# Two-block transformer with differential, retention, latent and position-biased attention and FFNs

A Trainium2 kernel in Tile, and a series of changes to it. Each change is traced through the code, then its result is given.

The kernel runs two transformer blocks on 256 tokens of width 1024. Weights stream in as pieces, are split into a high and a low `F32R` part, and each weight product is three matmuls into PSUM banks. Attention heads, norms and other side work are Python generators: `step` resumes every generator in `self.active` once, in launch order, between the weight units. Generators share the banks B01, B2 and B3 through `want` and `held`, and share SBUF tiles through deques such as `Lfree`, `pfree`, `ffree` and `rfree`. Tile adds the waits between engines from the order in which the instructions are traced, and gives rotating tiles such as tag `jk` a slot at their first write.

## The inputs

The reference program's inputs, by name, type and shape:

~~~text
x: float32 [1, 256, 1024]
p: float32 [1, 1, 256, 256]
g_mix: float32 [1, 1024]
w_in: float32 [1, 1024, 8192]
lam_q1: float32 [1, 64]
lam_k1: float32 [1, 64]
lam_q2: float32 [1, 64]
lam_k2: float32 [1, 64]
g_diff_sub: float32 [1, 128]
g_ret_sub: float32 [1, 4, 256]
w_branch_diff: float32 [1, 1024, 1024]
w_branch_ret: float32 [1, 1024, 1024]
w_out: float32 [1, 1024, 1024]
g_mlp: float32 [1, 1024]
w_ff1: float32 [1, 1024, 4096]
w_ff2: float32 [1, 4096, 1024]
g_ple: float32 [1, 1024]
w_ple_gate: float32 [1, 1024, 1024]
w_ple: float32 [1, 256, 1024]
g_final: float32 [1024]
positions_2: int32 [1, 256]
ffn1_norm_2: float32 [1, 1024]
ffn1_w_gate_2: float32 [1, 1024, 2816]
ffn1_w_up_2: float32 [1, 1024, 2816]
ffn1_w_down_2: float32 [1, 2816, 1024]
mix_norm_2: float32 [1, 1024]
w_in_2: float32 [1, 1024, 2208]
mla_q_norm_2: float32 [1, 384]
mla_w_uq_2: float32 [1, 384, 768]
mla_kv_norm_2: float32 [1, 256]
mla_w_ukv_2: float32 [1, 256, 1024]
w_out_2: float32 [1, 1024, 1024]
ffn2_norm_2: float32 [1, 1024]
ffn2_w_gate_2: float32 [1, 1024, 2816]
ffn2_w_up_2: float32 [1, 1024, 2816]
ffn2_w_down_2: float32 [1, 2816, 1024]
final_norm_2: float32 [1024]
~~~

## The kernel

This version passes the check below. Parts that the changes do not touch are left out, as marked.

~~~python
import math
from collections import deque
from contextlib import ExitStack
import numpy as np
import concourse.bacc as bacc
import concourse.bass as bass
import concourse.tile as tile
from concourse import mybir
from concourse.bass_utils import run_bass_kernel_spmd
F32 = mybir.dt.float32
F32R = mybir.dt.float32r
I32 = mybir.dt.int32
AF = mybir.ActivationFunctionType
OP = mybir.AluOpType
AX = mybir.AxisListType
S = 256
D = 1024
EPS = 1e-6
BIG = 1e32
LAM_INIT = 0.8 - 0.6 * math.exp(0.0)
SLOPES = [2.0 ** -(h + 1) for h in range(8)]
MLA_SCALE = 96.0 ** -0.5
RET_SCALE = 128.0 ** -0.5
N_RAW = 3
N_HL = 5
N_R = 12
L_PLE = 2
L_MIX = 3
L_FFN = 3
Y1 = 0
Y2 = 2
Y3 = 1
N_WARM = 6
N_L = 4
N_P = 2
N_F = 10
class Pair:
    def __init__(self, hi, lo):
        self.hi, self.lo = hi, lo
class Banks:
    def __init__(self, ps, name):
        self.tiles = [ps.tile([128, 512], F32, name=f"{name}_{b}") for b in range(2)]
    def __getitem__(self, key):
        return self.tiles[key[1]][(key[0],) + key[2:]]
class Net:
    def __init__(self, nc, tc, ctx, I, out):
        self.nc, self.tc, self.I, self.out = nc, tc, I, out
        self.sb = ctx.enter_context(tc.tile_pool(name="sb", bufs=1))
        self.tmp = ctx.enter_context(tc.tile_pool(name="tmp", bufs=2))
        self.ps = ctx.enter_context(tc.tile_pool(name="ps", bufs=1, space=bass.MemoryType.PSUM))
        ctx.enter_context(tc.manual_schedule())
        self.raw = [self.sb.tile([128, 2048], F32, name=f"raw{i}") for i in range(N_RAW)]
        self.wh = [self.sb.tile([128, 1024], F32R, name=f"wh{i}") for i in range(N_HL)]
        self.wl = [self.sb.tile([128, 1024], F32R, name=f"wl{i}") for i in range(N_HL)]
        self.rfree = deque(self.sb.tile([128, 1024], F32R, name=f"r{i}") for i in range(N_R))
        self.ffree = deque(self.sb.tile([128, 1024], F32, name=f"f{i}") for i in range(N_F))
        self.G = [Banks(self.ps, f"g{i}") for i in range(2)]
        self.B01 = Banks(self.ps, "b01")
        self.B2 = self.ps.tile([128, 512], F32, name="b2")
        self.B3 = self.ps.tile([128, 512], F32, name="b3")
        self.ng = 0
        self.nsmall = 0
        self.pieces = []
        self.units = []
        self.queue = deque()
        self.active = []
        self.wait = 0
        self.held = set()
        self.Lfree = deque(self.sb.tile([128, 2, 384], F32, name=f"L{i}") for i in range(N_L))
        self.pfree = deque(self.sb.tile([128, 2, 384], F32, name=f"pT{i}") for i in range(N_P))
    def R(self):
        self.minr = min(getattr(self, "minr", 99), len(self.rfree) - 1)
        return self.rfree.popleft()
    def Fs(self):
        self.minf = min(getattr(self, "minf", 99), len(self.ffree) - 1)
        return self.ffree.popleft()
    def freeR(self, *ts):
        self.rfree.extend(ts)
    def freeF(self, *ts):
        self.ffree.extend(ts)
    def small(self, n, dt=F32):
        self.nsmall += 1
        return self.sb.tile([128, n], dt, name=f"sm{self.nsmall}")
    def few(self, n, dt=F32):
        return self.tmp.tile([128, 8], dt, name="few", tag="few", bufs=96)[:, :n]
    def pair(self, n):
        hs = [self.R() for _ in range((n + 3) // 4)]
        ls = [self.R() for _ in range((n + 3) // 4)]
        p = Pair([hs[t // 4][:, t % 4 * 256:t % 4 * 256 + 256] for t in range(n)],
                 [ls[t // 4][:, t % 4 * 256:t % 4 * 256 + 256] for t in range(n)])
        p.slots = hs + ls
        p.hs, p.ls = hs, ls
        return p
    def mm(self, out, a, b, start, stop):
        self.nc.tensor.matmul(out, a, b, start=start, stop=stop, skip_group_check=True)
    def mm3(self, out, ah, al, bh, bl, start, stop):
        self.mm(out, ah, bh, start, False)
        self.mm(out, ah, bl, False, False)
        self.mm(out, al, bh, False, stop)
    def tr(self, out, a, n=128):
        self.nc.tensor.transpose(out, a, self.ident[:n, :n])
    def act(self, out, a, f=AF.Copy, **k):
        self.nc.scalar.activation(out, a, f, **k)
    def tt(self, out, a, b, op):
        self.nc.vector.tensor_tensor(out, a, b, op=op)
    def ts(self, out, a, s1, s2, op0, op1=None):
        if op1 is None:
            self.nc.vector.tensor_scalar(out, a, s1, None, op0=op0)
        else:
            self.nc.vector.tensor_scalar(out, a, s1, s2, op0=op0, op1=op1)
    def stt(self, out, a, s, b, op0, op1):
        self.nc.vector.scalar_tensor_tensor(out, a, s, b, op0=op0, op1=op1)
    def sub_hi(self, lo, z, hi):
        self.tt(lo, z, hi.bitcast(F32), OP.subtract)
# ... lines 115 to 138 left out
    def piece(self, parts, units):
        p = len(self.pieces)
        self.pieces.append(parts)
        for i, (off, size, u) in enumerate(units):
            u["piece"], u["off"], u["size"] = p, off, size
            u["last"] = i == len(units) - 1
            self.units.append(u)
    def dma_piece(self, p, part=None):
        if p >= len(self.pieces):
# ... lines 148 to 153 left out
    def wsrc(self, j):
        u = self.units[j]
        n = u["size"]
        return (self.raw[u["piece"] % N_RAW][:, u["off"]:u["off"] + n],
                self.wh[j % N_HL][:, :n], self.wl[j % N_HL][:, :n])
    def split_hi(self, upto):
        while self.nhi <= min(upto, len(self.units) - 1):
            src, hi, _ = self.wsrc(self.nhi)
            self.act(hi, src)
            self.nhi += 1
# ... lines 164 to 172 left out
    def wap(w, r0, nk, c0, n):
        return w[r0:r0 + 128 * nk, c0:c0 + n].rearrange("(k p) n -> p k n", p=128)
    def unit(self, pe, pre=None, post=None):
        return {"pe": pe, "pre": pre, "post": post}
    def run_units(self):
        held = deque()
        for i, u in enumerate(self.units):
            self.at = i
# ... lines 181 to 189 left out
            if u["post"]:
                held.append(u["post"])
            while held and (self.xstat or not getattr(held[0], "scaled", False)):
                held.popleft()()
    def launch(self, gen, gap=1, when=None):
        self.queue.append((gen, gap, when, self.at + 2))
    def step(self):
        for g in list(self.active):
            try:
                next(g)
            except StopIteration:
                self.active.remove(g)
        self.wait -= 1
        while self.queue and self.wait <= 0:
# ... lines 204 to 208 left out
            next(gen)
            self.active.append(gen)
    def now(self, gen):
        self.active.append(gen)
    def want(self, *banks):
        while self.held & set(banks):
            yield
    def get(self, free):
        while not free:
            yield
        return free.popleft()
# ... lines 220 to 248 left out
    def gemm(self, w, act, c0, kind, post, kts=range(8), r0=0, pre=None, n=512, scaled=False, per=None, halves=False):
        kts = list(kts)
        st = {}
        def begin():
            if pre:
                pre()
            st["g"] = self.G[self.ng % 2]
            self.ng += 1
        def outs():
            g = st["g"]
            if kind == "ws":
                return [g[:, t // 2, t % 2 * 256:t % 2 * 256 + 256] for t in range(4)]
            return [g[:, b, :n] for b in range(2)]
        def end():
            post(st["g"])
        end.scaled = scaled
        if halves:
            for h in range(2):
                def outs2(h=h):
                    return [st["g"][:, h, t * 256:t * 256 + 256] for t in range(2)]
                def end2(h=h):
                    post(st["g"], h)
                end2.scaled = scaled
                us = []
                for i in range(2):
                    f = self.ws_pe(outs2, act, kts[4 * i:4 * i + 4], i == 0, i == 1, 256)
                    us.append((1024 * i, 1024, self.unit(f, begin if h == i == 0 else None, end2 if i else None)))
                self.piece([(self.wap(w, r0 + 128 * kts[0], 8, c0 + 256 * h, 256), 0, 8, 256, 0, 256)], us)
            return
        per = per or (2 if n > 256 else 4)
        units = []
        for i in range(0, len(kts), per):
            ks = kts[i:i + per]
            first, last = i == 0, i + per >= len(kts)
            f = (self.ws_pe(outs, act, ks, first, last) if kind == "ws"
                 else self.as_pe(outs, act, ks, n, first, last))
            units.append((ks, self.unit(f, begin if first else None, end if last else None)))
        for i in range(0, len(units), 2):
            two = units[i:i + 2]
            ks = [k for u in two for k in u[0]]
            us, off = [], 0
            for kk, u in two:
                us.append((off, len(kk) * n, u))
                off += len(kk) * n
            self.piece([(self.wap(w, r0 + 128 * ks[0], len(ks), c0, n), 0, len(ks), n, 0, n)], us)
    def prologue(self):
        nc, sb, I = self.nc, self.sb, self.I
        x = I["x"]
        xt = [self.Fs(), self.Fs()]
        def load_x(h):
            for b in range(2):
                c = slice(h * 512, h * 512 + 512)
                nc.sync.dma_start(xt[b][:, c], x[0, b * 128:b * 128 + 128, c])
# ... lines 302 to 305 left out
        rows0 = sb.tile([8, 128], F32, name="rows0")
        rows = sb.tile([62, 128], F32, name="rows")
        def load_gain(name, n, dst):
            nc.sync.dma_start(dst, bass.AP(tensor=I[name].tensor, offset=I[name].offset, ap=[[128, n], [1, 128]]))
# ... lines 310 to 325 left out
        self.ones = sb.tile([128, 128], F32, name="ones")
        nc.gpsimd.memset(self.ones, 1.0)
        self.ident = sb.tile([128, 128], F32, name="ident")
# ... lines 329 to 331 left out
        self.g = sb.tile([128, 70], F32, name="gains")
        self.rb = sb.tile([128, 256], F32, name="rb")
        self.rb1 = sb.tile([128, 256], F32, name="rb1")
        self.diag = sb.tile([128, 2, 128], F32, name="diag")
        self.acc = [sb.tile([128, 256], F32, name=f"acc{i}") for i in range(2)]
# ... lines 337 to 340 left out
        gm = self.gc("g_mix")
        banks = [self.B01[:, 0], self.B01[:, 1], self.B2, self.B3] + [self.G[1][:, i % 2, i // 2 * 256:] for i in range(4)]
        def warm(n):
            for _ in range(n):
                self.mm(self.G[0][:, 0, 0:128], self.ones, self.ones, True, True)
        def transposes(ts):
            for t in ts:
                for b in range(2):
                    self.tr(banks[t][:, b * 128:b * 128 + 128], xt[b][:, t * 128:t * 128 + 128])
        warm(4)
        transposes(range(2))
        nc.tensor.transpose(self.B3[:, 504:512], rows0, self.ident[:8, :8])
        self.act(self.g[:, 0:8], self.B3[:, 504:512])
        transposes(range(2, 4))
        transposes(range(4, 8))
        warm(N_WARM)
        self.nhi = self.nlo = 0
        for t in range(8):
# ... lines 359 to 364 left out
        def stats():
            yield
            for i in range(2):
                x1 = self.xT[1].rearrange("p (a b c) -> p a b c", b=2, c=256)[:, :, i, :]
                self.act(x1, self.G[1][:, i].rearrange("p (a c) -> p a c", c=256))
            junk = self.Fs()
            ss, ms = self.few(2), self.few(2)
            self.act(junk, xt[0], AF.Square, accum_out=ss[:, 0:1])
            yield
            self.act(junk, xt[1], AF.Square, accum_out=ss[:, 1:2])
            yield
            self.ts(ms, ss, 1.0 / D, EPS, OP.mult, OP.add)
            self.rsqrt(ms, 2, self.r)
            self.make_diag()
            self.freeF(junk, *xt)
            for t in range(4):
                self.act(self.xtile(t), banks[t][:, 0:256])
# ... lines 382 to 386 left out
            yield
            nc.tensor.transpose(self.B2[:, 0:62], rows, self.ident[:62, :62])
            self.act(self.g[:, 8:70], self.B2[:, 0:62])
            yield
            yield from self.rest_of_prologue()
        self.xstat = False
        self.now(stats())
    def gc(self, name):
        r0 = self.gcol[name][0]
        return lambda t: self.g[:, r0 + t:r0 + t + 1]
    def rest_of_prologue(self):
        nc, sb, I = self.nc, self.sb, self.I
        s1, s2 = self.Fs(), self.Fs()
        self.dm = sb.tile([128, 384], F32, name="dm")
# ... lines 401 to 409 left out
        self.pt = sb.tile([128, 2, 256], F32, name="p_tok")
# ... lines 411 to 423 left out
        self.tt(lp, lv[:, 0::2, :], lv[:, 1::2, :], OP.mult)
        nc.vector.tensor_reduce(ls, lp, axis=AX.X, op=OP.add)
        le = self.few(2)
        self.act(le, ls, AF.Exp)
# ... lines 428 to 436 left out
        self.decay = sb.tile([128, 4, 384], F32, name="decay")
# ... lines 438 to 441 left out
    def positions(self):
        nc, sb = self.nc, self.sb
        f = self.Fs()
        posr, pk, neg = f.bitcast(I32)[:, 0:256], f[:, 256:512], f[:, 512:896]
        posc, pq = self.few(2, I32), self.small(2)
        P = self.I["positions_2"]
# ... lines 448 to 451 left out
        yield
        nc.vector.tensor_copy(pq, posc)
        nc.vector.tensor_copy(pk, posr)
        self.dm2, self.mask = self.decay[:, 0, :], self.decay[:, 1, :]
        for c, k, b in ((slice(0, 128), slice(0, 128), 0), (slice(128, 384), slice(0, 256), 1)):
# ... lines 457 to 477 left out
        self.CC = sb.tile([128, 2, 32], F32, name="rope_cos")
        self.SS = sb.tile([128, 2, 32], F32, name="rope_sin")
# ... lines 480 to 487 left out
    def causal(self, t, fill):
        for c in (slice(0, 128), slice(256, 384)):
            self.nc.gpsimd.affine_select(t[:, c], t[:, c], pattern=[[-1, 128]], compare_op=OP.is_ge, fill=fill,
                                         base=0, channel_multiplier=1)
    def make_diag(self, r=None):
        r = self.r if r is None else r
        for b in range(2):
            self.ts(self.diag[:, b, :], self.ident, r[:, b:b + 1], None, OP.mult)
    def bcast(self, rb):
        self.mm(self.B3[:, 256:512], self.ones, self.diag.rearrange("p a b -> p (a b)"), True, True)
        self.act(rb, self.B3[:, 256:512])
    def mean_sq(self, a, o):
        for b in range(2):
            self.mm(o[:, b:b + 1], a[:, b * 128:b * 128 + 128], self.mean_col, True, True)
# ... lines 502 to 520 left out
    def add_up(self, a, cs):
        for i, c in enumerate(cs[1:]):
            self.nc.gpsimd.tensor_tensor(a, a if i else cs[0], c, op=OP.add)
    def chain(self, ts, weighted=False, late=2):
# ... lines 525 to 527 left out
        for _ in range(late):
            yield
        yield from self.want("B3")
        o, ms = self.B3[:, 0:4], self.few(4)
        for i in range(2 if weighted else 1):
            self.mean_sq(self.acc[i], o[:, 2 * i:2 * i + 2])
# ... lines 534 to 541 left out
        yield
        yield from self.want("B3")
        self.bcast(self.rb)
        self.xstat = True
        if weighted:
            self.make_diag(self.r1)
            yield
            yield
            yield from self.want("B3")
            self.bcast(self.rb1)
            gf = self.gc("g_final")
# ... lines 553 to 558 left out
    def xtile(self, t):
        return self.xT[t // 4][:, t % 4 * 256:t % 4 * 256 + 256]
# ... lines 561 to 574 left out
    def group_tiles(c, h=None):
        return range(4 * c, 4 * c + 4) if h is None else range(4 * c + 2 * h, 4 * c + 2 * h + 2)
    def drop_x(self):
        if self.xn.slots:
            self.freeR(*self.xn.slots)
            self.xn.slots = []
    def lo_x(self, t, g):
        self.stt(self.nx.lo[t], self.xtile(t), g(t), self.nx.hi[t].bitcast(F32), OP.mult, OP.subtract)
    def rb2(self, rb=None):
        rb = self.rb if rb is None else rb
        return rb[:, None, :].to_broadcast([128, 2, 256])
    @staticmethod
    def v2(ap):
        return ap.rearrange("p (a b) -> p a b", b=256)
    def split2(self, zs, hi, lo):
        for _ in self.split2_later(zs, hi, lo):
            pass
# ... lines 592 to 607 left out
    def ev_tok(self, g, f=AF.Copy):
        s = self.Fs()
        for b in range(2):
            self.act(s[:, b * 512:b * 512 + 512], g[:, b], f, scale=self.r[:, b:b + 1])
        return s
    def block1_mix(self):
        w = self.I["w_in"][0]
        X = lambda: self.xn
        self.qa, self.ka, self.va = {}, {}, {}
        def qk(dst, key, c0, scale=None):
            def post(g):
                dst[key] = self.ev_rows(g, scale)
            self.gemm(w, X, c0, "ws", post, scaled=True)
        def vv(dst, key, c0, after=None):
            def post(g):
                dst[key] = self.ev_tok(g)
                if after:
                    after()
            self.gemm(w, X, c0, "as", post, scaled=True)
# ... lines 627 to 652 left out
        def rets():
            for c in range(2):
                self.rY[c] = self.Fs()
            for h in range(4):
                self.launch(self.ret_head(h), 2)
            self.launch(self.ret_norm(), 1, lambda: self.rn == 4 and len(self.rg) == 2)
        vv(self.ret, "v1", 4608, rets)
        def gr(c):
            def post(g):
                self.rg[c] = self.ev_tok(g, AF.Silu)
            self.gemm(w, X, 5120 + 512 * c, "as", post)
# ... lines 664 to 669 left out
            def sigmoid(f):
                self.act(f, f, AF.Sigmoid)
                yield
            def post(g):
                self.gate[key] = self.ev_rows(g)
                self.now(sigmoid(self.gate[key]))
                if drop:
                    self.drop_x()
# ... lines 678 to 683 left out
        def post_r(c):
            def post(g):
                f = self.gate["r", c]
                for b in range(2):
                    s = slice(b * 512, b * 512 + 512)
                    self.tt(f[:, s], f[:, s], g[:, b], OP.mult)
            return post
# ... lines 691 to 700 left out
                if c == 1:
                    self.freeR(*self.ya.slots, *self.yr.slots)
            return post
        def need(cond):
            return lambda: self.drain(cond)
        for c in range(2):
            self.gemm(self.I["w_branch_ret"][0], yr, 512 * c, "ws", post_r(c), pre=need(lambda: self.rfin))
        def need_a():
            self.drain(lambda: self.dfin[0] and self.dfin[1])
            if not hasattr(self, "mix"):
                self.mix = self.pair(8)
        for c in range(2):
            self.gemm(self.I["w_branch_diff"][0], ya, 512 * c, "ws", post_a(c), pre=need_a)
        def post_o(c):
            def post(g, h=None):
                def add(t):
                    i = t % 4
                    self.tt(self.xtile(t), self.xtile(t), g[:, i // 2, i % 2 * 256:i % 2 * 256 + 256], OP.add)
                ts = self.group_tiles(c, h)
                self.new_x(ts, add, self.gc("g_mlp"))
                if ts[-1] == 7:
                    self.freeR(*self.mix.slots)
                self.now(self.chain(ts))
            return post
        for c in range(2):
            self.gemm(self.I["w_out"][0], lambda: self.mix, 512 * c, "ws", post_o(c), halves=c == 1)
    def scores(self, q, k):
        for e in range(2):
            self.mm(self.B01[:, e, 0:128], q[e][:, 0:128], k[e][:, 0:128], True, True)
        for e in range(2):
            self.mm(self.B01[:, e, 128:384], q[e][:, 128:256], k[e], True, True)
    def softmax(self, logits, L):
        logits(L)
        nm, s, rs = self.few(4), self.few(4), self.few(4)
        for b, c in ((0, slice(0, 128)), (1, slice(128, 384))):
            self.nc.vector.tensor_reduce(nm[:, 2 * b:2 * b + 2], L[:, :, c], axis=AX.X, op=OP.max, negate=True)
        yield
        for b, c in ((0, slice(0, 128)), (1, slice(128, 384))):
            for e in range(2):
                i = 2 * b + e
                self.act(L[:, e, c], L[:, e, c], AF.Exp, bias=nm[:, i:i + 1], accum_out=s[:, i:i + 1])
        yield
        self.nc.vector.reciprocal(rs, s)
        return rs
    def probsT(self, ps, src, dst):
        for i in range(3):
            self.tr(ps[:, i * 128:i * 128 + 128], src[:, i * 128:i * 128 + 128])
        self.act(dst, ps[:, 0:384])
    def values(self, o, n, pT, v):
        for qb, ks in ((0, (0,)), (1, (0, 1))):
            for kb in ks:
                t = slice(qb * 128, qb * 128 + 128) if kb == 0 else slice(256, 384)
                self.mm(o[:, qb * n:qb * n + n], pT[:, t], v(kb), kb == 0, kb == qb)
    def diff_head(self, i, l):
        h = 4 * i + l
        c = slice(l * 256, l * 256 + 256)
        rows = (slice(0, 64), slice(64, 128))
        L = yield from self.get(self.Lfree)
        yield from self.want("B01")
        self.scores([self.qa[i][r, c] for r in rows], [self.ka[i][r, c] for r in rows])
        def logits(L):
            for e in range(2):
                self.stt(L[:, e], self.dm, -SLOPES[h], self.B01[:, e, 0:384], OP.mult, OP.add)
        rs = yield from self.softmax(logits, L)
        rl = self.few(2)
        self.ts(rl, rs[:, 1::2], self.lam[:, 0:1], None, OP.mult)
        for b, cc in ((0, slice(0, 128)), (1, slice(128, 384))):
            self.ts(L[:, 1, cc], L[:, 1, cc], rl[:, b:b + 1], None, OP.mult)
            self.stt(L[:, 0, cc], L[:, 0, cc], rs[:, 2 * b:2 * b + 1], L[:, 1, cc], OP.mult, OP.subtract)
        yield
        yield
        pT = yield from self.get(self.pfree)
        yield from self.want("B2")
        self.probsT(self.B2, L[:, 0], pT[:, 0])
        self.Lfree.append(L)
        yield
        yield from self.want("B3")
        o = self.B3[:, 0:256]
        self.values(o, 128, pT[:, 0], lambda kb: self.va[i][:, kb * 512 + l * 128:kb * 512 + l * 128 + 128])
        self.pfree.append(pT)
        Y = self.dY[i][:, c]
        self.act(Y, o)
        junk = self.tmp.tile([128, 256], F32, name="jk", tag="jk", bufs=2)
        for b in range(2):
            bs = slice(b * 128, b * 128 + 128)
            self.act(junk[:, bs], Y[:, bs], AF.Square, accum_out=self.dss[i][:, 2 * l + b:2 * l + b + 1])
        self.dn[i] += 1
    def split_rows(self, o, g, hi, lo):
        for a, gc, h in zip(o, g, hi):
            self.act(h, a, scale=gc)
        yield
        for a, gc, h, l in zip(o, g, hi, lo):
            self.stt(l, a, gc, h.bitcast(F32), OP.mult, OP.subtract)
    def diff_norm(self, i):
        self.freeF(self.qa[i], self.ka[i], self.va[i])
        ms = self.few(8)
        self.ts(ms, self.dss[i], 1.0 / 128, EPS, OP.mult, OP.add)
        r = self.rsqrt(ms, 8, self.dss[i])
        yield
        Y = self.dY[i]
        for l in range(4):
            for b in range(2):
                s = Y[:, l * 256 + b * 128:l * 256 + b * 128 + 128]
                self.ts(s, s, r[:, 2 * l + b:2 * l + b + 1], None, OP.mult)
        yield
        yield
        for p in range(2):
            yield from self.want("B2")
            self.held.add("B2")
            for l in (2 * p, 2 * p + 1):
                for b in range(2):
                    self.tr(self.B2[:, l % 2 * 256 + b * 128:l % 2 * 256 + b * 128 + 128],
                            Y[:, l * 256 + b * 128:l * 256 + b * 128 + 128])
            t = 4 * i + 2 * p
            yield from self.split_rows([self.B2[:, 0:256], self.B2[:, 256:512]], [self.gd[:, 0:1]] * 2,
                                       self.ya.hi[t:t + 2], self.ya.lo[t:t + 2])
            self.held.remove("B2")
            yield
        self.freeF(Y)
        self.dfin[i] = True
    def ret_head(self, h):
        c = slice(h * 256, h * 256 + 256)
        q, k = self.ret["q"][:, c], self.ret["k"][:, c]
        p = self.B2
        pT = yield from self.get(self.pfree)
        yield from self.want("B2")
        self.mm(p[:, 0:256], k[:, 0:128], q, True, True)
        self.mm(p[:, 256:384], k[:, 128:256], q[:, 128:256], True, True)
        self.stt(pT[:, 0], p[:, 0:384], RET_SCALE, self.decay[:, h, :], OP.mult, OP.mult)
        yield
        yield
        yield from self.want("B3")
        o = self.B3
        v = self.ret[f"v{h // 2}"]
        self.values(o, 256, pT[:, 0], lambda kb: v[:, kb * 512 + h % 2 * 256:kb * 512 + h % 2 * 256 + 256])
        self.pfree.append(pT)
        Y = self.rY[h // 2][:, h % 2 * 512:h % 2 * 512 + 512]
        self.act(Y, o)
        junk = self.tmp.tile([128, 256], F32, name="jk", tag="jk", bufs=2)
        for b in range(2):
            self.act(junk, Y[:, b * 256:b * 256 + 256], AF.Square, accum_out=self.rss[:, 2 * h + b:2 * h + b + 1])
        self.rn += 1
    def ret_norm(self):
        self.freeF(*self.ret.values())
        ms = self.few(8)
        self.ts(ms, self.rss, 1.0 / 256, EPS, OP.mult, OP.add)
        r = self.rsqrt(ms, 8, self.rss)
        yield
        def scale(h):
            for b in range(2):
                s = self.rY[h // 2][:, h % 2 * 512 + b * 256:h % 2 * 512 + b * 256 + 256]
                g = self.rg[h // 2][:, b * 512 + h % 2 * 256:b * 512 + h % 2 * 256 + 256]
                self.stt(s, s, r[:, 2 * h + b:2 * h + b + 1], g, OP.mult, OP.mult)
        scale(0)
        yield
        gr = self.gc("g_ret_sub")
        for h in range(4):
            if h < 3:
                scale(h + 1)
            yield from self.want("B3")
            self.held.add("B3")
            Y = self.rY[h // 2][:, h % 2 * 512:h % 2 * 512 + 512]
            o = [self.B3[:, j * 256:j * 256 + 256] for j in range(2)]
            for j in range(2):
                for b in range(2):
                    self.tr(o[j][:, b * 128:b * 128 + 128], Y[:, b * 256 + j * 128:b * 256 + j * 128 + 128])
            yield from self.split_rows(o, [gr(2 * h), gr(2 * h + 1)], self.yr.hi[2 * h:2 * h + 2],
                                       self.yr.lo[2 * h:2 * h + 2])
            self.held.remove("B3")
            yield
        self.freeF(*self.rY.values(), *self.rg.values())
        self.rfin = True
    def down_tiles(self):
        return [self.B01[:, t // 2, t % 2 * 256:t % 2 * 256 + 256] for t in range(4)] + \
               [(self.B2, self.B3)[t // 2][:, t % 2 * 256:t % 2 * 256 + 256] for t in range(4)]
    def down(self, w, i, r0, act, nk, first, last, post):
        for c in range(2):
            us = []
            if last and c == 1 and nk == 4:
                for h in range(2):
                    f = self.ws_pe(lambda h=h: self.down_tiles()[4 + 2 * h:6 + 2 * h], act, range(4), first, last, 256)
                    us.append((h * 1024, 1024, self.unit(f, None, lambda h=h: post(1, h))))
                self.piece([(self.wap(w, r0, nk, 512 + 256 * h, 256), 1024 * h, nk, 256, 0, 256) for h in range(2)], us)
                continue
            for j in range(0, nk, 2):
                f = self.ws_pe(lambda c=c: self.down_tiles()[4 * c:4 * c + 4], act, [j, j + 1],
                               first and j == 0, last and j + 2 == nk)
                p = (lambda c=c: post(c)) if j + 2 == nk else None
                us.append((j * 512, 1024, self.unit(f, None, p)))
            self.piece([(self.wap(w, r0, nk, 512 * c, 512), 0, nk, 512, 0, 512)], us)
    def split_free(self, f, hh):
        yield from self.split2_later([f[:, 0:512], f[:, 512:1024]], hh.hs[0], hh.ls[0])
        self.freeF(f)
# ... lines 894 to 923 left out
    def also(f, g):
        def both():
            if f:
                f()
            g()
        return both
    def side_of_ffn(self):
        self.now(self.p_split())
        self.now(self.positions())
# ... lines 933 to 946 left out
        def post_p(c):
            def post(g):
                f = self.pw[c] = self.Fs()
                for b in range(2):
                    self.act(f[:, b * 512:b * 512 + 512], g[:, b])
                if c == 1:
                    self.freeR(self.pp_slot)
            return post
# ... lines 955 to 966 left out
                def add(t):
                    if t % 2 == 0:
                        b = t % 4 // 2
                        self.tt(sg[b], sg[b], f[:, b * 512:b * 512 + 512], OP.mult)
                        x = self.xT[c][:, b * 512:b * 512 + 512]
                        self.tt(x, x, sg[b], OP.add)
# ... lines 973 to 981 left out
    def swiglu(self, pre, g_next, final=False):
# ... lines 983 to 985 left out
        def silu(f, n=1024):
            self.act(f[:, 0:n], f[:, 0:n], AF.Silu)
            yield
            for c in range(0, n, 512):
                self.tt(self.v2(f[:, c:c + 512]), self.v2(f[:, c:c + 512]), self.rb2(), OP.mult)
        def gate(i):
            def post(g):
                f = sg[i] = self.ev_rows(g)
                self.now(silu(f))
            self.gemm(wg, lambda: self.xn, 512 * i, "ws", post, scaled=True)
# ... lines 996 to 1004 left out
        def both():
            st = {}
            def begin():
                st["g"] = self.G[self.ng % 2]
                self.ng += 1
            def outs():
                return [st["g"][:, t // 2, t % 2 * 256:t % 2 * 256 + 256] for t in range(4)]
            def post():
                self.now(later(st["g"]))
# ... lines 1014 to 1025 left out
            for i in range(2):
                us = []
                for j in range(2):
                    k = 4 * i + 2 * j
                    f = self.ws_pe(outs, lambda: self.xn, [k, k + 1], k == 0, k == 6)
                    us.append((j * 1024, 1024, self.unit(f, begin if k == 0 else None, post if k == 6 else None)))
                self.piece([(self.wap(wg, 512 * i, 4, 2560, 256), 0, 4, 512, 0, 256),
                            (self.wap(wu, 512 * i, 4, 2560, 256), 0, 4, 512, 256, 256)], us)
# ... lines 1034 to 1057 left out
    def down_final(self, wd, i, nk):
        def outs(c):
            return lambda: [self.B01[:, c, :], (self.B2, self.B3)[c]]
        if i < 5:
            for c in range(2):
                us = []
                for j in range(0, nk, 2):
# ... lines 1065 to 1068 left out
                    p = (lambda: self.freeR(*self.h[i].slots)) if i < 4 and c == 1 and j + 2 == nk else None
                    us.append((j * 512, 1024, self.unit(f, None, p)))
                self.piece([(self.wap(wd, 512 * i, nk, 512 * c, 512), 0, nk, 512, 0, 512)], us)
            return
# ... lines 1073 to 1084 left out
    def first_block(self, outs, i, kts, c):
        def pe(hi, lo):
            self.as_pe(outs, lambda: self.h[i], kts, 512, False, i == 5, (0,))(hi, lo)
            self.put_off[c].append((self.as_pe(outs, lambda: self.h[i], kts, 512, False, i == 5, (1,)), hi, lo))
        return pe
    def finish(self, b, c):
        f, ss = self.xtok[b], self.fss[:, 2 * b + c:2 * b + c + 1]
        cs = [slice(0, 512), slice(512, 1024)]
        s = cs[c]
        o = self.B01[:, c, :] if b == 0 else (self.B2, self.B3)[c]
        self.stt(f[:, s], o, 0.5, f[:, s], OP.mult, OP.add)
        self.act(self.xsq[:, s], f[:, s], AF.Square, accum_out=ss)
# ... lines 1097 to 1108 left out
        def put_out():
            self.stt(f[:, s], f[:, s], r, self.grow[:, s], OP.mult, OP.mult)
            self.nc.sync.dma_start(self.out[0, rows, s], f[:, s])
# ... lines 1112 to 1114 left out
    def x_tokens(self):
# ... lines 1116 to 1124 left out
        for c in range(2):
            for b in range(2):
                p = (self.B01[:, 0], self.B01[:, 1], self.B2, self.B01[:, 0])[n]
                n += 1
                yield from self.want("B01", "B2")
                for i in range(4):
                    self.tr(p[:, i * 128:i * 128 + 128], self.xtile(4 * c + i)[:, b * 128:b * 128 + 128])
# ... lines 1132 to 1134 left out
    def block2_mix(self):
        w = self.I["w_in_2"][0]
        X = lambda: self.xn
# ... lines 1138 to 1155 left out
            def post(g):
                f = self.mla["qF", i] = self.Fs()
                for b in range(2):
                    self.act(f[:, b * 384:b * 384 + 384], g[:, b, 0:384], scale=self.rq[:, b:b + 1])
                self.now(self.rope(f))
            self.gemm(wq, lambda: self.cq, 384 * i, "as", post, kts=range(3), n=384,
                      pre=lambda: self.drain(lambda: self.latent))
        def ukv(i):
            def post(g):
# ... lines 1165 to 1167 left out
                for b in range(2):
# ... lines 1169 to 1173 left out
                    self.act(v, kv[:, :, 64:128], scale=self.rkv[:, b:b + 1])
                    self.nc.vector.tensor_copy(fk[:, :, 64:96], self.kr[:, b, None, :].to_broadcast([128, 4, 32]))
                if i == 1:
                    self.freeR(*self.cT)
# ... lines 1178 to 1180 left out
        def moba():
            for j in range(4):
                self.launch(self.attn_pair(j, "moba"))
        def post_m(key, scale):
            def post(g):
                self.m[key] = self.ev_rows(g, scale)
                if key == "k":
                    moba()
            return post
        def post_mv(g):
            self.drop_x()
            self.m["v"] = self.ev_tok(g)
# ... lines 1193 to 1209 left out
            def pe(hi, lo):
                o = self.oT[k // 4]
                for t in range(8):
                    c, p = slice(t * 128, t * 128 + 128), st[t // 4][:, t % 4 // 2, t % 2 * 256:t % 2 * 256 + 256]
                    self.mm3(p, hi[:, c], lo[:, c], o.hi[k % 4], o.lo[k % 4], k == 0 and t % 2 == 0, k == 7)
            def post():
                for c in range(2):
                    self.post_o2(c, st[c])
# ... lines 1218 to 1222 left out
        def add(t):
            i = t % 4
            self.tt(self.xtile(t), self.xtile(t), g[:, i // 2, i % 2 * 256:i % 2 * 256 + 256], OP.add)
# ... lines 1226 to 1231 left out
    def latents(self):
        ss, ms = self.few(4), self.few(4)
        junk = self.Fs()
        for b in range(2):
            self.act(junk[:, 0:384], self.cF[b][:, 0:384], AF.Square, scale=self.r[:, b:b + 1], accum_out=ss[:, b:b + 1])
            self.act(junk[:, 384:640], self.cF[b][:, 384:640], AF.Square, scale=self.r[:, b:b + 1],
                     accum_out=ss[:, 2 + b:3 + b])
        yield
# ... lines 1240 to 1244 left out
        def tiles(ts, o, bank):
            yield from self.want(bank)
            self.held.add(bank)
            for t, p in zip(ts, o):
                for b in range(2):
                    self.tr(p[:, b * 128:b * 128 + 128], self.cF[b][:, t * 128:t * 128 + 128])
            yield from self.split_rows(o, [gs[t] for t in ts], [his[t] for t in ts], [los[t] for t in ts])
            self.held.remove(bank)
        yield from tiles((0, 1), [self.B2[:, 0:256], self.B2[:, 256:512]], "B2")
        self.ts(ms[:, 0:2], ss[:, 0:2], 1.0 / 384, EPS, OP.mult, OP.add)
        self.ts(ms[:, 2:4], ss[:, 2:4], 1.0 / 256, EPS, OP.mult, OP.add)
# ... lines 1256 to 1259 left out
        self.cq, self.ckv = Pair(his[:3], los[:3]), Pair(his[3:], los[3:])
        yield from tiles((2, 3), [self.B3[:, 0:256], self.B3[:, 256:512]], "B3")
        yield from tiles((4,), [self.B01[:, 0, 0:256]], "B01")
        self.latent = True
        yield
        kr = self.kr = self.sb.tile([128, 2, 32], F32, name="kr")
        t1, t2 = (junk[:, i:i + 64].rearrange("p (b c) -> p b c", c=32) for i in (0, 64))
        for b in range(2):
            self.ts(t1[:, b], self.cF[b][:, 640:672], self.r[:, b:b + 1], None, OP.mult)
# ... lines 1269 to 1271 left out
        self.tt(kr, t1, t2, OP.add)
        self.freeF(junk, *self.cF.values())
    def rope(self, f):
        t = self.tmp.tile([128, 4, 32], F32, name="rt", tag="rt")
        for b in range(2):
            v = f[:, b * 384:b * 384 + 384].rearrange("p (h c) -> p h c", c=96)
            x, x1, x2 = v[:, :, 64:96], v[:, :, 64:80], v[:, :, 80:96]
            C = self.CC[:, b, None, :].to_broadcast([128, 4, 32])
# ... lines 1280 to 1286 left out
    def attn_pair(self, j, kind):
        if kind == "mla":
            qf, kf = self.mla["qF", j // 2], self.mla["kF", j // 2]
            T = self.Fs()
            yield from self.want("B2", "B3")
            for e in range(2):
                p = (self.B2, self.B3)[e]
                for i, f in enumerate((qf, kf)):
                    for b in range(2):
# ... lines 1296 to 1303 left out
            def logits(L):
                for e in range(2):
                    self.stt(L[:, e], self.B01[:, e, 0:384], MLA_SCALE, self.mask, OP.mult, OP.add)
        else:
            c = slice(j * 256, j * 256 + 256)
            rows = (slice(0, 64), slice(64, 128))
            q, k = ([self.m[n][r, c] for r in rows] for n in "qk")
            v, key = None, 1
            def logits(L):
                for e in range(2):
                    self.stt(L[:, e], self.dm2, -SLOPES[2 * j + e], self.B01[:, e, 0:384], OP.mult, OP.add)
        L = yield from self.get(self.Lfree)
        yield from self.want("B01")
        self.scores(q, k)
        if kind == "mla":
            self.freeF(T)
        rs = yield from self.softmax(logits, L)
        for _ in range(Y1):
            yield
        pT = yield from self.get(self.pfree)
        while v is None:
            v = self.m.get("v")
            if v is None:
                yield
        yield from self.want("B2", "B3")
        for e in range(2):
            self.probsT((self.B2, self.B3)[e], L[:, e], pT[:, e])
        self.Lfree.append(L)
        for _ in range(Y2):
            yield
        if key not in self.oT:
            self.oT[key] = self.pair(4)
        o = self.oT[key]
        yield from self.want("B2")
        p = self.B2[:, 0:256].rearrange("p (b e d) -> p b e d", e=2, d=64)
        for b, ks in ((0, (0,)), (1, (0, 1))):
            for e in range(2):
                for kb in ks:
                    t = slice(b * 128, b * 128 + 128) if kb == 0 else slice(256, 384)
                    self.mm(p[:, b, e], pT[:, e, t], v[:, kb * 512 + j * 128 + e * 64:kb * 512 + j * 128 + e * 64 + 64],
                            b == e == kb == 0, kb == b)
        self.pfree.append(pT)
        y = self.tmp.tile([128, 256], F32, name="jk", tag="jk", bufs=2)
        self.tt(y.rearrange("p (n d) -> p n d", d=64), self.B2[:, 0:256].rearrange("p (n d) -> p n d", d=64),
                rs[:, :, None].to_broadcast([128, 4, 64]), OP.mult)
        for _ in range(Y3):
            yield
        yield from self.want("B3")
        self.held.add("B3")
        z = self.B3[:, 0:256]
        for b in range(2):
            self.tr(z[:, b * 128:b * 128 + 128], y[:, b * 128:b * 128 + 128])
        self.act(o.hi[j], z)
        yield
        self.sub_hi(o.lo[j], z, o.hi[j])
        self.held.remove("B3")
        self.adone.add((kind, j))
        if kind == "mla":
            self.mla["n"] += 1
            if self.mla["n"] == 4:
                self.freeF(self.mla["v"])
        else:
            self.nmo += 1
            if self.nmo == 4:
                self.freeF(*self.m.values())
    def build(self):
        self.oT = {}
        self.block1_mix()
        self.relu_ffn()
        self.ple()
        self.swiglu("ffn1", "mix_norm_2")
        self.block2_mix()
        self.swiglu("ffn2", None, final=True)
        self.prologue()
        self.run_units()
NAMES = [
    "x", "p", "g_mix", "w_in", "lam_q1", "lam_k1", "lam_q2", "lam_k2", "g_diff_sub", "g_ret_sub", "w_branch_diff",
    "w_branch_ret", "w_out", "g_mlp", "w_ff1", "w_ff2", "g_ple", "w_ple_gate", "w_ple", "g_final", "positions_2",
    "ffn1_norm_2", "ffn1_w_gate_2", "ffn1_w_up_2", "ffn1_w_down_2", "mix_norm_2", "w_in_2", "mla_q_norm_2",
    "mla_w_uq_2", "mla_kv_norm_2", "mla_w_ukv_2", "w_out_2", "ffn2_norm_2", "ffn2_w_gate_2", "ffn2_w_up_2",
    "ffn2_w_down_2", "final_norm_2"]
def build(nc, tc, I, out):
    with ExitStack() as ctx:
        Net(nc, tc, ctx, I, out).build()
def kernel(**inputs):
    nc = bacc.Bacc("TRN2", target_bir_lowering=False, num_devices=1)
    arrays, aps = {}, {}
    for name in NAMES:
        a = np.ascontiguousarray(inputs[name])
        arrays[f"in_{name}"] = a
        aps[name] = nc.dram_tensor(f"in_{name}", a.shape, mybir.dt.from_np(a.dtype), kind="ExternalInput").ap()
    out = nc.dram_tensor("out", (1, S, D), F32, kind="ExternalOutput").ap()
# ... lines 1396 to 1400 left out
~~~

## The check

Each version is built for the chip and then run in the instruction-level simulator with its race detector on. The run must end, and the outputs must be finite and agree with the reference within bounds. A version can fail by a data race (a PSUM bank conflict among them), a semaphore race, a deadlock, NaN or inf, wrong values, a read of memory that it has not written, or a refusal by the build. The simulator fills memory that was never written with NaN and refuses most reads of bytes that still belong to an earlier tile. Tile gives a tile its slot at its first write; tiles of one tag take their slots in the order in which the code first writes them, while other ready work may be reordered; a deadlock over slots is found when the kernel is built.

## Change 1, to the kernel above

~~~diff
--- before.py
+++ after.py
@@ -27,10 +27,12 @@
 L_PLE = 2
 L_MIX = 3
 L_FFN = 3
-Y1 = 0
+Y1 = 2
 Y2 = 2
-Y3 = 1
-N_WARM = 6
+Y3 = 2
+HD = 1
+N_Y = 2
+N_WARM = 3
 N_L = 4
 N_P = 2
 N_F = 10
~~~

The change raises Y1 and Y3 to 2, lowers N_WARM to 3, and adds the constants HD and N_Y, which no shown code reads. Two things are to be checked: whether every y of tag jk has its transposes issued before the write that needs its slot, and whether ffree and rfree still hold a tile at each Fs and R call.

In `attn_pair`, `y` is first written by `self.tt` after `self.pfree.append(pT)`. Its readers, two `self.tr` into B3, come `Y3 = 2` yields later, behind `want("B3")`. Tag `jk` has two slots, `pfree` two tiles, and a pair holds B3 for one step, until `sub_hi`. Take successive pairs A, B, C, D. Earlier pairs hold B3 in successive steps, A stops behind them with its pT, B catches up, and both run `probsT` in step t. In t+2 both write y and return pT; C and D take these and run `probsT`.

In t+4 A holds B3 and transposes, B finds B3 held, C writes y into A's slot, and D's write finds the slots with B and C. B's transposes overwrite A's `z`, so they need A's `sub_hi`, traced in t+5 behind D's write on VectorE, and `manual_schedule` keeps each engine's instructions in the order written. D waits for B, B for A's `sub_hi`, and that for D.

`T` goes back at `self.freeF(T)`, ahead of the added yields, so the pops of `ffree` and `rfree` play no part in this circle.

Verdict: it deadlocks.

Result: the version deadlocked.

~~~text
DeadlockException: Deadlock detected!
Tile jk_7943 (needed by I-7944, InstTensorTensor from kernel.py::107) is waiting for a slot of tag 'jk' (without tag= or offset=, a tile's tag is its name) of pool 'tmp' (bufs=2); all of that tag's slots are held by jk_7881, jk_7935.
If the tiles on a line above must be live at the same time, raise bufs= for their tag or give some of them another tag.
  line 1398, in kernel: with tile.TileContext(nc) as tc:
~~~

## Change 2, to the kernel above

~~~diff
--- before.py
+++ after.py
@@ -27,7 +27,7 @@
 L_PLE = 2
 L_MIX = 3
 L_FFN = 3
-Y1 = 0
+Y1 = 1
 Y2 = 2
 Y3 = 1
 N_WARM = 6
~~~

The change raises Y1 from 0 to 1, so attn_pair yields once more between softmax and taking a pT tile. Two things are to be checked: whether at most two y tiles of tag jk await their transposes when another jk tile is first written, and whether each L tile returns to Lfree only after its last reader is issued.

A pair writes `y` in the step in which it returns its pT, at least `Y2 = 2` steps after its `probsT`. `N_P = 2` and `step` resumes pairs in launch order, so the pair two places behind gets a pT only after this write. If the write is in step w, that pair writes its own y in w+2 or later.

With `Y3 = 1` a pair asks for B3 one step after its write. A holder gives B3 up one step later, at `sub_hi`, ahead of the next pair's turn. The pair two ahead wrote by w-2 and has transposed by w, the pair directly ahead by w+1, this pair by w+2. So when the pair two behind writes, at most one y still awaits its transposes, and one of the two `jk` slots is free. The new yield enters none of these distances.

`L` is last read by the transposes of the second `probsT`; `rs` is a separate `few` tile. `self.Lfree.append(L)` stands after both calls and the new yield before them, so the next write of that tile is traced behind its readers.

Verdict: it passes the check.

Result: the version passed the check.

## Change 3, on top of change 2

~~~diff
--- before.py
+++ after.py
@@ -27,7 +27,7 @@
 L_PLE = 2
 L_MIX = 3
 L_FFN = 3
-Y1 = 1
+Y1 = 2
 Y2 = 2
 Y3 = 1
 N_WARM = 6
~~~

The change raises Y1 from 1 to 2, adding one yield in attn_pair between softmax and the get on pfree. Two things are to be checked: whether ffree and rfree are non-empty at every pop under the later frees, and whether the transposes of each y precede, in issue order, the jk write that reuses its slot.

`T`, which an mla pair pops through `Fs`, goes back at `self.freeF(T)` after `scores`, ahead of the new yield. `self.oT[key] = self.pair(4)` takes two r tiles per kind, four of `N_R = 12`. The printed frees behind the new yield are those of `self.mla["v"]` and `self.m.values()`, run in the same resumption as the last `self.adone.add((kind, j))`. The output projection's `pe` multiplies `o.hi[k % 4]` and `o.lo[k % 4]` of all eight pairs, so these frees precede its end, and the `Fs` calls of `ffn2` follow it. The deques keep their supply.

A pair writes `y` in step w, when it returns its pT. With two pT tiles, the pair two behind starts `probsT` no earlier than w and, with `Y2 = 2`, writes in w+2 or later. With `Y3 = 1` and one-step holds on B3, the pair two ahead has transposed by w, the next by w+1, this one by w+2, earlier in launch order than the pair two behind. A `jk` slot is free at each write, whatever `Y1` is.

Verdict: it passes the check.

Result: the version passed the check.

## Change 4, on top of change 3

~~~diff
--- before.py
+++ after.py
@@ -29,8 +29,10 @@
 L_FFN = 3
 Y1 = 2
 Y2 = 2
-Y3 = 1
-N_WARM = 6
+Y3 = 2
+HD = 1
+N_Y = 2
+N_WARM = 3
 N_L = 4
 N_P = 2
 N_F = 10
@@ -67,6 +69,7 @@
         self.wait = 0
         self.held = set()
         self.Lfree = deque(self.sb.tile([128, 2, 384], F32, name=f"L{i}") for i in range(N_L))
+        self.yfree = deque(self.sb.tile([128, 256], F32, name=f"y{i}") for i in range(N_Y))
         self.pfree = deque(self.sb.tile([128, 2, 384], F32, name=f"pT{i}") for i in range(N_P))
     def R(self):
         self.minr = min(getattr(self, "minr", 99), len(self.rfree) - 1)
@@ -727,7 +730,6 @@
     def scores(self, q, k):
         for e in range(2):
             self.mm(self.B01[:, e, 0:128], q[e][:, 0:128], k[e][:, 0:128], True, True)
-        for e in range(2):
             self.mm(self.B01[:, e, 128:384], q[e][:, 128:256], k[e], True, True)
     def softmax(self, logits, L):
         logits(L)
@@ -780,7 +782,7 @@
         self.pfree.append(pT)
         Y = self.dY[i][:, c]
         self.act(Y, o)
-        junk = self.tmp.tile([128, 256], F32, name="jk", tag="jk", bufs=2)
+        junk = self.tmp.tile([128, 256], F32, name="jk", tag="jk", bufs=1)
         for b in range(2):
             bs = slice(b * 128, b * 128 + 128)
             self.act(junk[:, bs], Y[:, bs], AF.Square, accum_out=self.dss[i][:, 2 * l + b:2 * l + b + 1])
@@ -836,7 +838,7 @@
         self.pfree.append(pT)
         Y = self.rY[h // 2][:, h % 2 * 512:h % 2 * 512 + 512]
         self.act(Y, o)
-        junk = self.tmp.tile([128, 256], F32, name="jk", tag="jk", bufs=2)
+        junk = self.tmp.tile([128, 256], F32, name="jk", tag="jk", bufs=1)
         for b in range(2):
             self.act(junk, Y[:, b * 256:b * 256 + 256], AF.Square, accum_out=self.rss[:, 2 * h + b:2 * h + b + 1])
         self.rn += 1
@@ -1334,8 +1336,9 @@
         if key not in self.oT:
             self.oT[key] = self.pair(4)
         o = self.oT[key]
-        yield from self.want("B2")
-        p = self.B2[:, 0:256].rearrange("p (b e d) -> p b e d", e=2, d=64)
+        y = yield from self.get(self.yfree)
+        yield from self.want("B3")
+        p = self.B3[:, 0:256].rearrange("p (b e d) -> p b e d", e=2, d=64)
         for b, ks in ((0, (0,)), (1, (0, 1))):
             for e in range(2):
                 for kb in ks:
@@ -1343,20 +1346,23 @@
                     self.mm(p[:, b, e], pT[:, e, t], v[:, kb * 512 + j * 128 + e * 64:kb * 512 + j * 128 + e * 64 + 64],
                             b == e == kb == 0, kb == b)
         self.pfree.append(pT)
-        y = self.tmp.tile([128, 256], F32, name="jk", tag="jk", bufs=2)
-        self.tt(y.rearrange("p (n d) -> p n d", d=64), self.B2[:, 0:256].rearrange("p (n d) -> p n d", d=64),
+        self.tt(y.rearrange("p (n d) -> p n d", d=64), self.B3[:, 0:256].rearrange("p (n d) -> p n d", d=64),
                 rs[:, :, None].to_broadcast([128, 4, 64]), OP.mult)
         for _ in range(Y3):
             yield
-        yield from self.want("B3")
-        self.held.add("B3")
-        z = self.B3[:, 0:256]
+        yield from self.want("B01")
+        z = self.B01[:, 1, 0:256]
         for b in range(2):
             self.tr(z[:, b * 128:b * 128 + 128], y[:, b * 128:b * 128 + 128])
-        self.act(o.hi[j], z)
-        yield
+        self.yfree.append(y)
+        if HD:
+            self.nc.vector.tensor_copy(o.hi[j], z)
+        else:
+            self.held.add("B3")
+            self.act(o.hi[j], z)
+            yield
+            self.held.remove("B3")
         self.sub_hi(o.lo[j], z, o.hi[j])
-        self.held.remove("B3")
         self.adone.add((kind, j))
         if kind == "mla":
             self.mla["n"] += 1
~~~

The change sets Y3 to 2, takes y from yfree, moves value products to B3 and z to B01, writes o.hi on VectorE, reorders scores, and trims jk and N_WARM. Two things are to be checked: whether z in B01 is read by tensor_copy and sub_hi before another generator overwrites it, and whether pairs waiting on yfree and pfree always progress.

With `HD = 1` no `yield` lies between the two `self.tr` into `z = self.B01[:, 1, 0:256]` and `self.sub_hi(o.lo[j], z, o.hi[j])`; `tensor_copy` stands between them. `scores` is likewise followed by `logits(L)` before the first yield of `softmax`. `step` resumes one generator at a time, so another generator's write to B01 is traced after these reads and Tile puts it behind them. `latents` does hold B01 across a yield, and `want("B01")` respects that. Each content of B01 is read in time.

A pair takes L, then pT, then y. The owner of a y needs only an unheld B3 to trace its products and run `self.pfree.append(pT)`, then `Y3 = 2` resumptions and an unheld B01 to reach `self.yfree.append(y)`. It asks for no L or pT, and the holds of `latents` end after one yield. So y tiles return, which lets pT tiles return, which lets L tiles return.

Both remaining `jk` calls say `bufs=1`. Each such tile is touched only by its own two Squares on ScalarE, so one slot is enough.

Verdict: it passes the check.

Result: the version passed the check.

## Change 5, on top of change 2

~~~diff
--- before.py
+++ after.py
@@ -28,9 +28,11 @@
 L_MIX = 3
 L_FFN = 3
 Y1 = 1
-Y2 = 2
+Y2 = 1
 Y3 = 1
-N_WARM = 6
+HD = 1
+N_Y = 2
+N_WARM = 3
 N_L = 4
 N_P = 2
 N_F = 10
@@ -67,6 +69,7 @@
         self.wait = 0
         self.held = set()
         self.Lfree = deque(self.sb.tile([128, 2, 384], F32, name=f"L{i}") for i in range(N_L))
+        self.yfree = deque(self.sb.tile([128, 256], F32, name=f"y{i}") for i in range(N_Y))
         self.pfree = deque(self.sb.tile([128, 2, 384], F32, name=f"pT{i}") for i in range(N_P))
     def R(self):
         self.minr = min(getattr(self, "minr", 99), len(self.rfree) - 1)
@@ -727,7 +730,6 @@
     def scores(self, q, k):
         for e in range(2):
             self.mm(self.B01[:, e, 0:128], q[e][:, 0:128], k[e][:, 0:128], True, True)
-        for e in range(2):
             self.mm(self.B01[:, e, 128:384], q[e][:, 128:256], k[e], True, True)
     def softmax(self, logits, L):
         logits(L)
@@ -780,7 +782,7 @@
         self.pfree.append(pT)
         Y = self.dY[i][:, c]
         self.act(Y, o)
-        junk = self.tmp.tile([128, 256], F32, name="jk", tag="jk", bufs=2)
+        junk = self.tmp.tile([128, 256], F32, name="jk", tag="jk", bufs=1)
         for b in range(2):
             bs = slice(b * 128, b * 128 + 128)
             self.act(junk[:, bs], Y[:, bs], AF.Square, accum_out=self.dss[i][:, 2 * l + b:2 * l + b + 1])
@@ -836,7 +838,7 @@
         self.pfree.append(pT)
         Y = self.rY[h // 2][:, h % 2 * 512:h % 2 * 512 + 512]
         self.act(Y, o)
-        junk = self.tmp.tile([128, 256], F32, name="jk", tag="jk", bufs=2)
+        junk = self.tmp.tile([128, 256], F32, name="jk", tag="jk", bufs=1)
         for b in range(2):
             self.act(junk, Y[:, b * 256:b * 256 + 256], AF.Square, accum_out=self.rss[:, 2 * h + b:2 * h + b + 1])
         self.rn += 1
@@ -1334,8 +1336,9 @@
         if key not in self.oT:
             self.oT[key] = self.pair(4)
         o = self.oT[key]
-        yield from self.want("B2")
-        p = self.B2[:, 0:256].rearrange("p (b e d) -> p b e d", e=2, d=64)
+        y = yield from self.get(self.yfree)
+        yield from self.want("B3")
+        p = self.B3[:, 0:256].rearrange("p (b e d) -> p b e d", e=2, d=64)
         for b, ks in ((0, (0,)), (1, (0, 1))):
             for e in range(2):
                 for kb in ks:
@@ -1343,20 +1346,23 @@
                     self.mm(p[:, b, e], pT[:, e, t], v[:, kb * 512 + j * 128 + e * 64:kb * 512 + j * 128 + e * 64 + 64],
                             b == e == kb == 0, kb == b)
         self.pfree.append(pT)
-        y = self.tmp.tile([128, 256], F32, name="jk", tag="jk", bufs=2)
-        self.tt(y.rearrange("p (n d) -> p n d", d=64), self.B2[:, 0:256].rearrange("p (n d) -> p n d", d=64),
+        self.tt(y.rearrange("p (n d) -> p n d", d=64), self.B3[:, 0:256].rearrange("p (n d) -> p n d", d=64),
                 rs[:, :, None].to_broadcast([128, 4, 64]), OP.mult)
         for _ in range(Y3):
             yield
-        yield from self.want("B3")
-        self.held.add("B3")
-        z = self.B3[:, 0:256]
+        yield from self.want("B01")
+        z = self.B01[:, 1, 0:256]
         for b in range(2):
             self.tr(z[:, b * 128:b * 128 + 128], y[:, b * 128:b * 128 + 128])
-        self.act(o.hi[j], z)
-        yield
+        self.yfree.append(y)
+        if HD:
+            self.nc.vector.tensor_copy(o.hi[j], z)
+        else:
+            self.held.add("B3")
+            self.act(o.hi[j], z)
+            yield
+            self.held.remove("B3")
         self.sub_hi(o.lo[j], z, o.hi[j])
-        self.held.remove("B3")
         self.adone.add((kind, j))
         if kind == "mla":
             self.mla["n"] += 1
~~~

The change sets Y2 to 1, draws y from yfree, puts value products in B3 and z in B01, copies o.hi on VectorE, merges the scores loops, and trims jk and N_WARM. Two things are to be checked: whether y rejoins yfree only after its transposes are issued, and whether B01 and B3 contents are consumed before any other generator writes there.

`y` is popped by `self.get(self.yfree)`, written by `self.tt` from B3, and read by the two `self.tr` into `z`. `self.yfree.append(y)` is the next statement after those transposes. The y tiles are fixed tiles of pool `sb`, so the next pair's `self.tt` into the same tile is a later write to the same bytes, and Tile places it behind the two reads. y rejoins the deque in the right order.

In B3 the six value matmuls and the `self.tt` that reads their 256 columns lie in one resumption; so do the transposes and the `act` of `probsT`. In B01 `scores` and `logits(L)` share a resumption, and so do `self.tr`, `tensor_copy` and `sub_hi` on `z`, since `HD = 1` skips the branch with a yield. No other generator can trace a write in between.

`Y2 = 1` still leaves `probsT` ahead of the products in the same generator. The two `jk` calls left agree on `bufs=1`, and each tile there has only its own ScalarE Squares.

Verdict: it passes the check.

Result: the version passed the check.

## Change 6, on top of change 5

~~~diff
--- before.py
+++ after.py
@@ -27,7 +27,7 @@
 L_PLE = 2
 L_MIX = 3
 L_FFN = 3
-Y1 = 1
+Y1 = 2
 Y2 = 1
 Y3 = 1
 HD = 1
@@ -730,6 +730,7 @@
     def scores(self, q, k):
         for e in range(2):
             self.mm(self.B01[:, e, 0:128], q[e][:, 0:128], k[e][:, 0:128], True, True)
+        for e in range(2):
             self.mm(self.B01[:, e, 128:384], q[e][:, 128:256], k[e], True, True)
     def softmax(self, logits, L):
         logits(L)
~~~

The change raises Y1 to 2 and splits the loop of scores again, so both 128-column products precede both 256-column ones. Two things are to be checked: whether each start=True matmul in a B01 bank leaves the other product's data intact, and whether pairs waiting for pT, y and L tiles can all progress with the extra yield.

For each e the bank `self.B01[:, e]` gets columns 0 to 127 from one matmul and 128 to 383 from another. Both carry start and stop, and neither adds to earlier data. By the Trainium skill, "PSUM — Partial Sum Buffer", such a start clears the written-bits of the 2 KiB bank and not its data, and the matmul overwrites only its own columns. So the 256-column product leaves the 128 earlier columns as they are, also with the other bank's matmul between. `logits` reads all 384 columns in the same resumption.

A pair takes L, then pT, then y, and gives each back later in the same generator. The owner of a y needs only B3 unheld to run `self.pfree.append(pT)`; after `Y3 = 1` yields it needs only B01 unheld, then transposes and runs `self.yfree.append(y)`. A pT owner waits for a y, an L owner for a pT, a new pair for an L; the chain ends at the y owner, which waits for none of these tiles. With `Y1 = 2`, L is kept four steps from `scores` to `probsT`, and the tile still returns.

Verdict: it passes the check.

Result: the version passed the check.

## Change 7, on top of change 3

~~~diff
--- before.py
+++ after.py
@@ -28,7 +28,7 @@
 L_MIX = 3
 L_FFN = 3
 Y1 = 2
-Y2 = 2
+Y2 = 1
 Y3 = 1
 N_WARM = 6
 N_L = 4
~~~

The change lowers Y2 from 2 to 1, so attn_pair yields once rather than twice between probsT and the value products. Two things are to be checked: whether pairs queued on the B3 hold issue their y transposes before later pairs write a jk tile into the same slot, and whether pT is filled by both probsT calls before the products read it.

`y` is first written by `self.tt` when its pair returns pT; its transposes into B3 come `Y3 = 1` step later, behind `want("B3")`. Each pair then holds B3 until `sub_hi` a step later. `jk` has two slots and `pfree` two tiles. Earlier pairs, a step apart, hold B3 in successive steps, so the next two, A and B, stop at `want("B2", "B3")`, each with a pT, and run `probsT` together in step t. With `Y2 = 1` both write y and return pT in t+1, and C and D take those tiles and run `probsT`.

In t+2 A holds B3 and transposes, B finds B3 held and yields, C writes y into A's slot, and D's write finds the slots with B and C. B's transposes overwrite A's `z`, so they wait for A's `sub_hi`. That is traced in t+3, on VectorE, behind D's write, and `manual_schedule` keeps each engine's instructions in the order written. D waits for B, B for A's `sub_hi`, and that for D.

Each `probsT` ends in `self.act(dst, ps[:, 0:384])`, traced before the products of the same generator, so pT is filled when read.

Verdict: it deadlocks.

Result: the version deadlocked.

~~~text
DeadlockException: Deadlock detected!
Tile jk_7993 (needed by I-7994, InstTensorTensor from kernel.py::105) is waiting for a slot of tag 'jk' (without tag= or offset=, a tile's tag is its name) of pool 'tmp' (bufs=2); all of that tag's slots are held by jk_7958, jk_7985.
If the tiles on a line above must be live at the same time, raise bufs= for their tag or give some of them another tag.
  line 1396, in kernel: with tile.TileContext(nc) as tc:
~~~
